# Adaptive-modulation column sums during the first MLP: reduction moved from the vector engine to the scalar engine, with a new semaphore and scratch view

A Trainium2 kernel in raw Bass, reviewed for correctness before it was run.

## The reference

~~~python
import math
import jax, jax.numpy as jnp
from jax import lax
import numpy as np
D_MODEL = 2048
BATCH = 1
SEQ = 256
DEPTH = 2
N_MIXERS = 2
N_A_LAYERS = (DEPTH + 1) // 2
N_B_LAYERS = DEPTH // 2
DA_HEAD_DIM = 128
DA_HEADS = D_MODEL // (2 * DA_HEAD_DIM)
SW_HEAD_DIM = 64
SW_HEADS = D_MODEL // SW_HEAD_DIM
SW_KV_HEADS = SW_HEADS // 8
SW_GROUP = SW_HEADS // SW_KV_HEADS
SW_QKV_WIDTH = (SW_HEADS + 2 * SW_KV_HEADS) * SW_HEAD_DIM
WINDOW = 128
Q_BLOCK = 128
D_FF = 4 * D_MODEL
ROPE_THETA = 10000.0
LN_EPS = 1e-5
ALPHA = (2 * DEPTH) ** 0.25
BETA = (8 * DEPTH) ** -0.25
N_MOD = 6
kernel_name = "hybrid_diffattn_swa_sink_deepnorm_adaln"
def rope_tables(seq, dim):
    inv = 1.0 / (ROPE_THETA ** (jnp.arange(0, dim, 2, dtype=jnp.float32) / dim))
    ang = jnp.arange(seq, dtype=jnp.float32)[:, None] * inv[None, :]
    return jnp.cos(ang), jnp.sin(ang)
def apply_rope(x, cos, sin):
    bshape = (x.shape[1],) + (1,) * (x.ndim - 3) + (cos.shape[-1],)
    cs = cos.reshape(bshape).astype(x.dtype)
    sn = sin.reshape(bshape).astype(x.dtype)
    x1, x2 = jnp.split(x, 2, axis=-1)
    return jnp.concatenate([x1 * cs - x2 * sn, x2 * cs + x1 * sn], axis=-1)
def layer_norm(x, g, b):
    xf = x.astype(jnp.float32)
    mu = jnp.mean(xf, axis=-1, keepdims=True)
    var = jnp.mean(jnp.square(xf - mu), axis=-1, keepdims=True)
    y = (xf - mu) * lax.rsqrt(var + LN_EPS)
    return (y * g.astype(jnp.float32) + b.astype(jnp.float32)).astype(x.dtype)
def diff_attention(h, w_qkv, w_o, lq1, lk1, lq2, lk2, subln_g, layer_idx, cos, sin):
    B, S, _ = h.shape
    H, d = DA_HEADS, DA_HEAD_DIM
    q, k, v = jnp.split(h @ w_qkv, 3, axis=-1)
    q = apply_rope(q.reshape(B, S, 2 * H, d), cos, sin) * (d ** -0.5)
    k = apply_rope(k.reshape(B, S, 2 * H, d), cos, sin)
    v = v.reshape(B, S, H, 2 * d)
    lam_init = 0.8 - 0.6 * math.exp(-0.3 * layer_idx)
    f32 = jnp.float32
    lam = (jnp.exp(jnp.sum(lq1.astype(f32) * lk1.astype(f32)))
           - jnp.exp(jnp.sum(lq2.astype(f32) * lk2.astype(f32))) + lam_init)
    nb = S // Q_BLOCK
    q_blocks = q.reshape(B, nb, Q_BLOCK, 2 * H, d).transpose(1, 0, 2, 3, 4)
    kpos = jnp.arange(S)
    def block(args):
        qb, n = args
        s = jnp.einsum('bqhd,bkhd->bhqk', qb, k).astype(f32)
        qpos = n * Q_BLOCK + jnp.arange(Q_BLOCK)
        s = jnp.where(kpos[None, :] <= qpos[:, None], s, -jnp.inf)
        p = jax.nn.softmax(s, axis=-1).reshape(B, H, 2, Q_BLOCK, S)
        a = (p[:, :, 0] - lam * p[:, :, 1]).astype(v.dtype)
        return jnp.einsum('bhqk,bkhe->bqhe', a, v)
    o = lax.map(block, (q_blocks, jnp.arange(nb)))
    o = o.transpose(1, 0, 2, 3, 4).reshape(B, S, H, 2 * d)
    of = o.astype(f32)
    of = of * lax.rsqrt(jnp.mean(of * of, axis=-1, keepdims=True) + LN_EPS)
    o = (of * subln_g.astype(f32) * (1.0 - lam_init)).astype(h.dtype)
    return o.reshape(B, S, H * 2 * d) @ w_o
def sliding_window_attention(h, w_qkv, b_qkv, sinks, w_o, b_o, cos, sin):
    B, S, _ = h.shape
    H, KV, G, d = SW_HEADS, SW_KV_HEADS, SW_GROUP, SW_HEAD_DIM
    qkv = h @ w_qkv + b_qkv
    q = qkv[..., :H * d].reshape(B, S, KV, G, d)
    k = qkv[..., H * d:(H + KV) * d].reshape(B, S, KV, d)
    v = qkv[..., (H + KV) * d:].reshape(B, S, KV, d)
    q = apply_rope(q, cos, sin) * (d ** -0.5)
    k = apply_rope(k, cos, sin)
    nb = S // Q_BLOCK
    qb = q.reshape(B, nb, Q_BLOCK, KV, G, d)
    kb = k.reshape(B, nb, Q_BLOCK, KV, d)
    vb = v.reshape(B, nb, Q_BLOCK, KV, d)
    pad = ((0, 0), (1, 0), (0, 0), (0, 0), (0, 0))
    kw = jnp.concatenate([jnp.pad(kb, pad)[:, :-1], kb], axis=2)
    vw = jnp.concatenate([jnp.pad(vb, pad)[:, :-1], vb], axis=2)
    f32 = jnp.float32
    s = jnp.einsum('bnqkgd,bnjkd->bnkgqj', qb, kw).astype(f32)
    blk = jnp.arange(nb)[:, None]
    qpos = blk * Q_BLOCK + jnp.arange(Q_BLOCK)[None, :]
    kpos = blk * Q_BLOCK - Q_BLOCK + jnp.arange(2 * Q_BLOCK)[None, :]
    diff = qpos[:, :, None] - kpos[:, None, :]
    valid = (diff >= 0) & (diff < WINDOW) & (kpos[:, None, :] >= 0)
    s = jnp.where(valid[None, :, None, None], s, -jnp.inf)
    sink = sinks.astype(f32).reshape(1, 1, KV, G, 1, 1)
    m = jnp.maximum(jnp.max(s, axis=-1, keepdims=True), sink)
    e = jnp.exp(s - m)
    p = e / (jnp.sum(e, axis=-1, keepdims=True) + jnp.exp(sink - m))
    o = jnp.einsum('bnkgqj,bnjkd->bnqkgd', p.astype(v.dtype), vw)
    return o.reshape(B, S, H * d) @ w_o + b_o
def squared_relu_mlp(h, w_up, w_down):
    return jnp.square(jax.nn.relu(h @ w_up)) @ w_down
def setup_inputs(seed: int = 0) -> dict:
    key = jax.random.key(seed)
    ks = jax.random.split(key, 24)
    f32 = jnp.float32
    def nrm(k, shape, s):
        return jax.random.normal(k, shape, f32) * s
    D = D_MODEL
    return {
        "x": nrm(ks[0], (BATCH, SEQ, D), 1.0),
        "c": nrm(ks[1], (BATCH, D), 1.0),
        "w_ada": nrm(ks[2], (DEPTH, D, N_MOD * D), 0.2 * D ** -0.5),
        "b_ada": nrm(ks[3], (DEPTH, N_MOD * D), 0.02),
        "ln_mix_g": 1.0 + nrm(ks[4], (DEPTH, D), 0.02),
        "ln_mix_b": nrm(ks[5], (DEPTH, D), 0.02),
        "ln_mlp_g": 1.0 + nrm(ks[6], (DEPTH, D), 0.02),
        "ln_mlp_b": nrm(ks[7], (DEPTH, D), 0.02),
        "w_up": nrm(ks[8], (DEPTH, D, D_FF), D ** -0.5),
        "w_down": nrm(ks[9], (DEPTH, D_FF, D), BETA * D_FF ** -0.5),
        "a_w_qkv": nrm(ks[10], (N_A_LAYERS, D, 3 * D), D ** -0.5),
        "a_w_o": nrm(ks[11], (N_A_LAYERS, D, D), BETA * D ** -0.5),
        "a_lambda_q1": nrm(ks[12], (N_A_LAYERS, DA_HEAD_DIM), 0.1),
        "a_lambda_k1": nrm(ks[13], (N_A_LAYERS, DA_HEAD_DIM), 0.1),
        "a_lambda_q2": nrm(ks[14], (N_A_LAYERS, DA_HEAD_DIM), 0.1),
        "a_lambda_k2": nrm(ks[15], (N_A_LAYERS, DA_HEAD_DIM), 0.1),
        "a_subln_g": 1.0 + nrm(ks[16], (N_A_LAYERS, 2 * DA_HEAD_DIM), 0.02),
        "b_w_qkv": nrm(ks[17], (N_B_LAYERS, D, SW_QKV_WIDTH), D ** -0.5),
        "b_b_qkv": nrm(ks[18], (N_B_LAYERS, SW_QKV_WIDTH), 0.02),
        "b_sinks": nrm(ks[19], (N_B_LAYERS, SW_HEADS), 0.5),
        "b_w_o": nrm(ks[20], (N_B_LAYERS, D, D), BETA * D ** -0.5),
        "b_b_o": nrm(ks[21], (N_B_LAYERS, D), 0.02),
    }
def reference(x, c, w_ada, b_ada, ln_mix_g, ln_mix_b, ln_mlp_g, ln_mlp_b, w_up, w_down,
              a_w_qkv, a_w_o, a_lambda_q1, a_lambda_k1, a_lambda_q2, a_lambda_k2, a_subln_g,
              b_w_qkv, b_b_qkv, b_sinks, b_w_o, b_b_o):
    S = x.shape[1]
    cos_a, sin_a = rope_tables(S, DA_HEAD_DIM)
    cos_b, sin_b = rope_tables(S, SW_HEAD_DIM)
    c_act = jax.nn.silu(c)
    for i in range(DEPTH):
        mod = (c_act @ w_ada[i] + b_ada[i])[:, None, :]
        sh_a, sc_a, g_a, sh_m, sc_m, g_m = jnp.split(mod, N_MOD, axis=-1)
        h = x * (1.0 + sc_a) + sh_a
        if i % N_MIXERS == 0:
            j = i // N_MIXERS
            y = diff_attention(h, a_w_qkv[j], a_w_o[j], a_lambda_q1[j], a_lambda_k1[j],
                               a_lambda_q2[j], a_lambda_k2[j], a_subln_g[j], i, cos_a, sin_a)
        else:
            j = i // N_MIXERS
            y = sliding_window_attention(h, b_w_qkv[j], b_b_qkv[j], b_sinks[j], b_w_o[j],
                                         b_b_o[j], cos_b, sin_b)
        x = layer_norm(ALPHA * x + (1.0 + g_a) * y, ln_mix_g[i], ln_mix_b[i])
        h = x * (1.0 + sc_m) + sh_m
        y = squared_relu_mlp(h, w_up[i], w_down[i])
        x = layer_norm(ALPHA * x + (1.0 + g_m) * y, ln_mlp_g[i], ln_mlp_b[i])
    return x
_drawn_inputs = setup_inputs
def setup_inputs(seed=0):
    import zlib
    import numpy as np
    out = dict(_drawn_inputs(seed))
    spreads = {}
    factors = {'a_lambda_q2': 3.091,
     'a_lambda_k2': 3.1,
     'a_subln_g': 22.42,
     'b_b_qkv': 7.227,
     'b_sinks': 8.0,
     'b_b_o': 3.819}
    for name, (base, spread) in spreads.items():
        noise = np.random.default_rng([zlib.crc32(name.encode()), seed]).standard_normal(out[name].shape)
        drawn = base * np.exp(spread * noise) if base else spread * noise
        out[name] = __import__('jax').numpy.asarray(drawn.astype(out[name].dtype))
    for name, factor in factors.items():
        out[name] = (out[name] * factor).astype(out[name].dtype)
    return out
~~~

## The kernel before

This version passed the check below.

Parts that the change does not touch are left out, as marked.

~~~python
import math
from contextlib import ExitStack
import numpy as np
import concourse.bass as bass
from concourse import mybir
F32 = mybir.dt.float32
F32R = mybir.dt.float32r
BF16 = mybir.dt.bfloat16
ALU = mybir.AluOpType
ACT = mybir.ActivationFunctionType
AX_X = mybir.AxisListType.X
ds = bass.ds
P = 128
D = 2048
S = 256
NT = S // P
DEPTH = 2
KT = D // P
NC = 512
NCH = D // NC
SUB = 8
SPLITS = 6
Q = 4
RAW = 5
DFF = 4 * D
QUARTERS = DFF // D
HA, DHA = 8, 128
HB, DHB, KVB = 32, 64, 4
THETA = 10000.0
EPS = 1e-5
ALPHA = (2 * DEPTH) ** 0.25
LAM_INIT = 0.8 - 0.6 * math.exp(-0.3 * 0)
SCALE_A = DHA ** -0.5
SCALE_B = DHB ** -0.5
ADA_W = 1024
ADA_SLOTS = 4
PRE = 4 * KT
PRE_SLOTS = 12
PE_PIECES = [2, 6, 10] + [KT * j + n for j in (1, 2, 3) for n in (4, 6)]
BY_PE = len(PE_PIECES)
def pre_subtile(s):
    return s // 2 % 2, 2 * (s // 4) + s % 2
def pe_pieces(n):
    return sum(p < n for p in PE_PIECES)
MASKED = -1e30
ON_CHIP = (0, 1)
BY_SCALAR = (0,)
T0_FIRST = 2
T0_B = T0_FIRST + 16 + (0 if 0 in ON_CHIP else 4 * QUARTERS)
CHUNKS = [(0, 0), (0, 1), (1, 0), (1, 1), (0, 2), (1, 2), (0, 3), (1, 3)]
HALF = 4
TAIL = 2
FIRST_ADA = [6, 7]
MOD = {(0, "a"): 0, (0, "m"): 2, (1, "a"): 4, (1, "m"): 6}
MLP_ADA = {0: [], 1: [5], 2: [1, 5], 4: [1, 3, 5, 7], 5: [0, 1, 3, 5, 7], 6: [0, 1, 3, 5, 6, 7],
           7: [0, 1, 3, 4, 5, 6, 7], 8: [0, 1, 2, 3, 4, 5, 6, 7]}
MLP_PIECES = (4 * [4] + [7, 8, 7, 8] + 2 * (4 * [6] + [7, 8, 8, 8]) + 4 * [6] + 3 * [4],
              [(i + 1) * 32 // 28 - i * 32 // 28 for i in range(28)] + 3 * [0])
ADA_A = {0: [], 2: [4, 5], 4: [1, 3, 5, 7], 5: [0, 1, 2, 5, 6], 6: [0, 1, 2, 4, 6, 7], 7: [0, 1, 2, 4, 5, 6, 7],
         8: [0, 1, 2, 3, 4, 5, 6, 7]}
PIECES_A = [0, 2, 7, 7, 8, 8, 8, 7, 7, 7, 6, 7, 8, 7, 5, 2]
UNITS_A = 2 * HA
S_BASE = (UNITS_A, 0)
LEAD = (-4, -1, 2, 5)
FIRST_LEAD = (1, 4, 7, 10)
UNIT_AT = {24 * (u // 4 + 1) + (FIRST_LEAD if u < 4 else LEAD)[u % 4]: u for u in range(UNITS_A)}
PAIRED = [(0, 0), (0, 1), (1, 0), (1, 1), (0, 2), (1, 2), (0, 3), (1, 3)]
PAIRED_SUB = [(j, n) for j in range(2) for n in range(4)] + [(0, 4), (0, 5), (1, 4), (1, 5), (0, 6), (1, 6), (0, 7), (1, 7)]
PAIRED_RAW = [(0, 0), (0, 1), (1, 0), (1, 1), (2, 0), (3, 0), (2, 1), (3, 1)]
PAIRED_SECOND = (13, 54)
def raw_order(b):
    return PAIRED_RAW if b in PAIRED_SECOND else [(n // 2, n % 2) for n in range(8)]
def raw_place(b, n):
# ... lines 74 to 78 left out
UNITS_B = HB
UNIT_AT_B = {8 * (50 + i) + 3 + k: 8 * i + k for i in range(NCH) for k in range(8)}
MLP_HALVES = (12, 2)
MLP_GATE = (8, 0)
READY = 6
def mlp_pieces(layer, b):
    return MLP_ADA[MLP_PIECES[layer][b]]
def mlp_sum(layer, b):
    before, after = sum(MLP_PIECES[layer][:b - 1]) // KT, sum(MLP_PIECES[layer][:b]) // KT
    return before if b > 0 and after > before else None
class Count:
    def __init__(self):
        self.n = 0
    def at(self, plus=0, times=1, over=1):
        return ((self.n // over) + plus) * times
class State:
    def __init__(self):
        self.block = Count()
        self.ada = Count()
        self.t0 = Count()
        self.t1 = Count()
        self.rope = Count()
        self.up = Count()
        self.turned = Count()
        self.bc = [0, 0]
        self.bc_units = [0, 0]
        self.h = 0
        self.affine = 0
        self.steps = 0
def trunk(nc, x_in, c_in, w_ada, b_ada, ln_mix_g, ln_mix_b, ln_mlp_g, ln_mlp_b, w_up, w_down,
          a_w_qkv, a_w_o, a_lambda_q1, a_lambda_k1, a_lambda_q2, a_lambda_k2, a_subln_g,
          b_w_qkv, b_b_qkv, b_sinks, b_w_o, b_b_o, ident_in, mask_in, rope_a_in, rope_b_in, out):
    with ExitStack() as ctx:
        place = [-(-nc.sbuf_base // 32) * 32]
        def sb(name, shape, dt=F32, at=None):
            if at is None:
                at = place[0]
                place[0] += -(-int(np.prod(shape[1:])) * 4 // 32) * 32
            return nc.alloc_sbuf_tensor_at(name, shape, dt, offset=at)
        def sem(name):
            return ctx.enter_context(nc.semaphore(name))
        raw_at = place[0]
        raw = sb("raw", [P, RAW, 4, NC])
        w_hi = sb("w_hi", [P, SPLITS, 2, NC], F32R)
        w_lo = sb("w_lo", [P, RAW, 4, NC], F32R, at=raw_at)
        h_hi = sb("h_hi", [P, KT, S], F32R)
        h_lo = sb("h_lo", [P, KT, S], F32R)
        f_at = place[0]
        f_hi = sb("f_hi", [P, KT, S], F32R)
# ... lines 128 to 137 left out
        ones = sb("ones", [P, P])
        mask32 = sb("mask32", [P, 2 * P + 1])
        mask = sb("mask", [P, 2 * P + 1], BF16)
        not_first = sb("not_first", [P, 1])
        ident16 = sb("ident16", [P, P], BF16)
        rope_a = sb("rope_a", [P, NT, 3, DHA // 2])
        rope_b = sb("rope_b", [P, NT, 3, DHB // 2])
        cvec = sb("cvec", [P, P])
        zeros = sb("zeros", [P, 8])
        lnvec = sb("lnvec", [P, 4, DEPTH, KT])
        bvec = sb("bvec", [P, DEPTH * 6 * KT])
        mod = sb("mod", [P, 8 * KT])
        s1 = sb("s1", [P, KT])
        s2 = sb("s2", [P, KT])
        stats = sb("stats", [P, NT, NCH, 6])
        mv = sb("mv", [P, NT, 2])
        rstd = sb("rstd", [P, 4])
        nmr = sb("nmr", [P, NT])
        minus_half = sb("minus_half", [P, 4])
        lam = sb("lam", [P, 8])
        sink = sb("sink", [P, HB])
        small = sb("small", [P, 2, 8, 4])
        gsub = sb("gsub", [P, 2])
        R, RR, SQ = work[:, 0], work[:, 1], work[:, 2]
        def up_rows(tile):
            return tile.rearrange("p t n -> p (t n)")
        def by_feature(rows, c):
            return rows.rearrange("p (t m c e) -> p c t m e", t=NT, m=4, c=4)[:, c]
        def by_token(rows, a):
            return rows.rearrange("p (m t a q) -> p a t m q", m=4, t=NT, a=4)[:, a]
        def rows32(tile, i):
            return tile[32 * i:32 * i + 32]
        flat = y.rearrange("p t d -> p (t d)")
        def ada_pre(slot):
            return ada_f[:, slot] if slot < 8 else flat[:, (slot - 8) * ADA_W:(slot - 7) * ADA_W]
        q_a = flat[:, 0:1024].rearrange("p (k s) -> p k s", s=S)
        k_a = flat[:, 1024:2048].rearrange("p (k s) -> p k s", s=S)
        v_a = flat[:, 2048:3072].rearrange("p (t n) -> p t n", t=NT)
        p_a = flat[:, 3072:3584].rearrange("p (h k) -> p h k", h=2)
        a_a = flat[:, 3584:3840]
        at_a = flat[:, 3840:4096]
        on_a = R[:, 0, 0:2 * P]
        junk = R[:, 0, 2 * P:4 * P]
        wflat = work.rearrange("p w t n -> p (w t n)")
        q_b = [flat[:, 1024 * i:1024 * (i + 1)].rearrange("p (k s) -> p k s", s=S) for i in range(2)]
        k_b = flat[:, 2048:4096].rearrange("p (a k s) -> p a k s", a=2, s=S)
        p_b = [wflat[:, 512 * i:512 * i + 512].rearrange("p (h k) -> p h k", h=2) for i in range(2)]
        kk = wflat[:, 0:1024].rearrange("p (t g a e) -> p t g a e", t=NT, g=KVB, a=2)
        v_b = wflat[:, 1024:2560].rearrange("p (i g e) -> p i g e", i=3, g=KVB)
# ... lines 187 to 190 left out
        pair = ctx.enter_context(nc.psum_tensor("pair", [P, 2, NT, NC], F32))
        turn = ctx.enter_context(nc.psum_tensor("turn", [P, 2, 2 * NC], F32))
# ... lines 193 to 202 left out
        T = [turn[:, 0].rearrange("p (k s) -> p k s", s=S), turn[:, 1].rearrange("p (k s) -> p k s", s=S)]
# ... lines 204 to 240 left out
        silu_e = sem("silu_e")
        lam_in = sem("lam_in")
        silu_ready = sem("silu_ready")
        x_loaded = [sem(f"x_loaded{i}") for i in range(NCH)]
        x_affine = sem("x_affine")
        centered = sem("centered")
        stored = sem("stored")
        slots = {}
        for name in ("s0", "s1", "a0", "a1", "pv", "ot"):
            slots[name] = (sem(name + "_full"), sem(name + "_free"))
        nb_ready = sem("nb_ready")
        a_ready = sem("a_ready")
        et_ready = sem("et_ready")
        ssq_ready = sem("ssq_ready")
        orstd_ready = sem("orstd_ready")
        oh_ready = sem("oh_ready")
        den_ready = sem("den_ready")
        y_clear = sem("y_clear")
        kz_ready = sem("kz_ready")
        vb_ready = sem("vb_ready")
        v_placed = sem("v_placed")
        kv_bias_arrived = sem("kv_bias_arrived")
        up_blocks = sem("up_blocks")
        up_moved = sem("up_moved")
        up_hi_ready = sem("up_hi_ready")
        def bank(c):
            return turn[:, (c % 4) // 2, (c % 2) * NC:(c % 2 + 1) * NC].rearrange("p (k s) -> p k s", s=P)
        def scaled(c):
            return work[:, 1 + (c % 4) // 2, c % 2].rearrange("p (k s) -> p k s", s=P)
        def chunk(tile):
            return tile.rearrange("p t n -> p (t n)").rearrange("p (k s) -> p k s", s=S)
        def wait(eng, s, value):
            if not (isinstance(value, int) and value <= 0):
                eng.wait_ge(s, value)
        def span(start, n):
            return slice(start, start + n)
        def w_rows(w, row, col):
            return w[span(row, 4 * P), span(col, NC)].rearrange("(k p) n -> p k n", p=P)
        def ada_src(layer, part, half, kt):
            col = part * D + half * ADA_W
            return w_ada[layer, kt * P:(kt + 1) * P, span(col, ADA_W)]
        block = ctx.enter_context(nc.Block())
        @block.sync
        def _(sp):
            st = State()
            def load_ada(src):
                a = st.ada
                if a.n >= PRE + ADA_SLOTS:
                    sp.wait_ge(ada_added, a.at(1))
# ... lines 290 to 304 left out
            def load_raw(quarter, src):
                if quarter >= RAW:
                    sp.wait_ge(used, raw_used(quarter - RAW))
                slot = quarter % RAW
                sp.dma_start(raw[:, slot], src).then_inc(raw_arrived[slot], 16)
            def load_half(v, q):
                load_raw(Q * v + q, w_rows(a_w_qkv[0], (2 * v + q // 2) * 4 * P, q % 2 * D))
# ... lines 312 to 354 left out
            sp.dma_start(mask32[:], mask_in).then_inc(loads, 16)
            sp.dma_start(rope_a[:], rope_a_in.rearrange("(t p) c f -> p t c f", p=P)).then_inc(loads, 16)
            sp.dma_start(rope_b[:], rope_b_in.rearrange("(t p) c f -> p t c f", p=P)).then_inc(loads, 16)
            load_pre(10)
# ... lines 359 to 362 left out
            st.block.n += 2
            def qkv_a(col):
                return lambda q: w_rows(a_w_qkv[0], q * 4 * P, col)
            for i in range(2, 12):
# ... lines 367 to 406 left out
        def _(act):
            st = State()
            def split_hi(n):
                b = st.block
                slot, k = raw_place(b.n, n)
                act.wait_ge(raw_arrived[slot], 16 * ((Q * b.n + raw_order(b.n)[n][0]) // RAW + 1))
                act.wait_ge(used, b.at(0, SUB) + n + 1)
                act.activation(w_hi[:, (b.n * SUB + n) % SPLITS], raw[:, slot, k:k + 2],
                               ACT.Copy).then_inc(hi_ready, 1)
            def block_done(b):
                act.wait_ge(used, (b + 1) * SUB + SPLITS)
# ... lines 418 to 430 left out
            def up_relu(b, pp):
                block_done(b)
                wait(act, t_full[0], st.t0.at())
                act.activation(R, pair[:, pp], ACT.Relu).then_inc(evacuated, 1)
            def up_square(j):
                def run():
                    act.wait_ge(t_full[0], st.t0.at(1))
                    wait(act, f_ready, st.up.at())
                    act.activation(SQ.rearrange("p t n -> p (t n)"), turn[:, 0], ACT.Square)
                    act.activation(f_hi[:, 4 * j:4 * j + 4], T[0], ACT.Square).then_inc(t_free[0], 1)
                    st.t0.n += 1
                    st.up.n += 1
                return run
            def up_move(first, last):
                def run():
                    act.wait_ge(up_blocks, st.turned.n + 1)
                    for i in range(first, last):
                        a, c = i // 4, i % 4
                        ins = act.activation(by_token(rows32(up_rows(RR), c), a),
                                             by_feature(rows32(turn[:, 0], a), c), ACT.Copy)
                    if last == 16:
                        ins.then_inc(up_moved, 1)
                return run
            def up_square_there(j):
                def run():
                    st.turned.n += 1
                    act.wait_ge(up_moved, st.turned.n)
                    wait(act, f_ready, st.up.at())
                    act.activation(SQ.rearrange("p t n -> p (t n)"), up_rows(RR), ACT.Square)
                    act.activation(f_hi[:, 4 * j:4 * j + 4], chunk(RR), ACT.Square).then_inc(up_hi_ready, 1)
                    st.up.n += 1
                return run
            def turned_half(dst, t, scale):
                def run():
                    act.wait_ge(t_full[0], st.t0.at(1))
                    act.activation(dst[:, :, t * P:(t + 1) * P], T_a, ACT.Copy, scale=scale).then_inc(t_free[0], 1)
                    st.t0.n += 1
                return run
            def turned_pair(dst, b, t, scale):
                def run():
                    act.wait_ge(t_full[0], st.t0.at(1))
                    act.activation(dst[:, :, t * P:(t + 1) * P],
                                   pair[:, (b + 1) % 2, t].rearrange("p (k s) -> p k s", s=P), ACT.Copy,
                                   scale=scale).then_inc(t_free[0], 1)
                    st.t0.n += 1
                return run
            def k_turned(t):
                def run():
                    wait(act, y_clear, 2)
                    act.wait_ge(t_full[0], st.t0.at(1))
                    src = pair[:, 0, t].rearrange("p (k s) -> p k s", s=P)
                    for a in range(2):
                        rows = slice(a * DHB, (a + 1) * DHB)
                        last = act.activation(k_b[rows, a, :, t * P:(t + 1) * P], src[rows], ACT.Copy)
                    last.then_inc(t_free[0], 1)
                    st.t0.n += 1
                return run
# ... lines 488 to 494 left out
            def v_copy(b, pp):
                block_done(b)
                act.activation(v_a, pair[:, pp], ACT.Copy).then_inc(evacuated, 1)
            def load_bc(slot, *rows):
                wait(act, bc_free[slot], st.bc[slot])
                for i, (row, n) in enumerate(rows):
                    dst = bc[:, slot].rearrange("p a n -> p (a n)")[:, NC * i:NC * i + n]
                    act.dma_start(dst, row.partition_broadcast(P)).then_inc(bc_arrived[slot], 16)
                st.bc[slot] += 1
            def load_gate_bias(layer, part, half):
# ... lines 505 to 516 left out
            def first_hi(j):
                for part in range(2):
                    k = span(4 * j + 2 * part, 2)
                    act.wait_ge(x_taken, 2 * j + part + 1)
                    act.activation(h_hi[:, k], chunk(work[:, 1 + j % 2])[:, span(2 * part, 2)],
                                   ACT.Copy).then_inc(h_hi_ready, 1)
            def xn(t, j):
                act.activation(x[:, t, j * NC:(j + 1) * NC], x[:, t, j * NC:(j + 1) * NC], ACT.Identity,
                               bias=nmr[:, t:t + 1], scale=rstd[:, t:t + 1]).then_inc(xn_ready, 1)
            def norm(site, base):
                def xn_chunk(c):
                    xn(*CHUNKS[c])
                def scale(c):
# ... lines 530 to 532 left out
                    for i in range(4):
                        k = 4 * j + i
                        ins = act.activation(scaled(c)[:, i], bank(c)[:, i], ACT.Identity,
                                             bias=s2[:, k:k + 1], scale=s1[:, k:k + 1])
                    ins.then_inc(chunk_scaled, 1)
                load_affine(0)()
                load_affine(1)()
# ... lines 540 to 568 left out
            act.activation(RR[0:KT, 0, 0:P], R[0:KT, 0, 0:P], ACT.Exp, scale=-1.0).then_inc(silu_e, 1)
            act.wait_ge(t_full[0], 1)
            act.activation(cvec[:], turn[:, 0, 0:P], ACT.Copy).then_inc(t_free[0], 1)
            act.wait_ge(t_full[0], 2)
            act.activation(lnvec[:].rearrange("p a l k -> p (a l k)"), turn[:, 0, P:2 * P], ACT.Copy)
            act.activation(bvec[:].rearrange("p (l k) -> p l k", l=DEPTH), turn[:, 0, 2 * P:4 * P].rearrange("p (l k) -> p l k", l=DEPTH)[:, :, 0:6 * KT],
                           ACT.Copy).then_inc(t_free[0], 1)
            st.t0.n += T0_FIRST
            block_(n1=1)
# ... lines 578 to 591 left out
            def attend(m):
                def exps(u):
# ... lines 594 to 600 left out
                    last.then_inc(slots["s0"][1], 1)
                def turned(u):
                    n = (u % 2 + 1) * P
                    act.wait_ge(slots["a0"][0], u + 1)
                    wait(act, slots["pv"][0], u)
                    act.activation(at_a[:, 0:n], turned_a[:, 0:n], ACT.Copy).then_inc(slots["a0"][1], 1)
                def square(u):
                    act.wait_ge(slots["pv"][0], u + 1)
                    wait(act, ssq_ready, u)
                    wait(act, orstd_ready, u - 1)
                    act.activation(junk, values_a, ACT.Square, scale=1 / 16,
                                   accum_out=small[:, u % 2, 4, 0:1]).then_inc(ssq_ready, 1)
                def normed(u):
                    act.wait_ge(orstd_ready, u + 1)
# ... lines 615 to 628 left out
                if m - 8 in UNIT_AT:
                    square(UNIT_AT[m - 8])
                if m - 7 in UNIT_AT:
                    turned(UNIT_AT[m - 7])
                if m - 5 in UNIT_AT:
                    exps(UNIT_AT[m - 5])
            for i in range(2, 12):
                hk = {0: load_gate_bias(0, 2, i // 2 - 1)} if i in (2, 4) else {}
                for t in range(NT if i % 3 and i > 2 else 0):
                    hk[6 + t] = turned_half(*((q_a, t, SCALE_A) if i % 3 == 1 else (k_a, t, 1.0)))
                for t in range(NT if i in (2, 3) else 0):
                    hk[(4 + t, 1 + 2 * t)[i - 2]] = turned_half((q_a, k_a)[i - 2], t, (SCALE_A, 1.0)[i - 2])
                block_(before=v_copy if i % 3 == 0 else None, at=3, hooks=hk, beside=attend)
            block_(before=v_copy, at=3, beside=attend)
            block_(beside=attend)
            for j in range(2, NCH):
                block_(beside=attend)
            def mlp(layer, site, base):
                norm(site, base)
                block_(n0=READY)
                halves, gate_at = MLP_HALVES[layer], MLP_GATE[layer]
                for b in range(8 * QUARTERS - 1):
                    i = b % 8
                    hk = {6: load_affine(b + 1)} if b in (1, 2) else {}
                    for half in range(2):
                        if mlp_sum(layer, b + 2) == gate_at + half:
                            hk[0] = load_gate_bias(layer, 5, half)
                    if layer == 1 and b == 8 * QUARTERS - 3:
                        hk[0] = load_last_rows
                    if layer in ON_CHIP:
                        if i < 4 and layer in BY_SCALAR:
                            hk[3], hk[4] = up_move(0, 8), up_move(8, 16)
                        if i < 4:
                            hk[5] = up_square_there(i)
                        block_(before=up_relu if i < 4 else None, hooks=hk, at=2)
                        continue
                    block_(before=up_relu if i < 4 else None, later=(4, up_square(i)) if i < 4 else None, hooks=hk)
            ln_rows["now"] = (ln_mix_g[0], ln_mix_b[0])
            mlp(0, 1, 20)
            ln_rows["now"] = (ln_mlp_g[0], ln_mlp_b[0])
            norm(2, 28)
            def load_qkv_bias(j):
                return lambda: load_bc(0, (b_b_qkv[0, j * NC:(j + 1) * NC], NC))
            def load_kv_bias():
                act.wait_ge(h_ready, 36)
                act.dma_start(kv_bias, b_b_qkv[0, 4 * NC:5 * NC].partition_broadcast(P)).then_inc(kv_bias_arrived, 16)
            block_(n0=READY, hooks={6: load_kv_bias})
            def load_gate_bias_b(half):
                col = 2 * D + half * ADA_W
# ... lines 678 to 680 left out
            def attend_b(m):
                def exps(u):
# ... lines 683 to 690 left out
                    last.then_inc(slots[f"s{u % 2}"][1], 1)
                def turned(u):
                    n = (u % 2 + 1) * P
                    act.wait_ge(slots["a0"][0], UNITS_A + u + 1)
                    act.wait_ge(slots["pv"][0], UNITS_A + u)
                    act.activation(et_b[:, :, 0:n], turned_b[:, :, 0:n], ACT.Copy).then_inc(slots["a0"][1], 1)
                def hi(u):
                    act.wait_ge(slots["pv"][0], UNITS_A + u + 1)
                    i, k, rows, qt, q = unit_b(u)
                    act.activation(f_hi[rows, span(4 * i + k, 2), q], values_b[rows], ACT.Copy).then_inc(oh_ready, 1)
                if m - 5 in UNIT_AT_B:
                    exps(UNIT_AT_B[m - 5])
# ... lines 703 to 723 left out
        def _(dve):
            st = State()
            def link(ins):
                st.steps += 1
                ins.then_inc(step, 1)
                dve.wait_ge(step, st.steps)
            def split_lo(n):
# ... lines 731 to 735 left out
            def pre_tile():
# ... lines 737 to 744 left out
                else:
                    dve.wait_ge(ada_added, ADA_SLOTS + BY_PE + n - pe_pieces(n))
                    ins = dve.scalar_tensor_tensor(dst, src, cvec[:, n % KT:n % KT + 1], dst, ALU.mult, ALU.add)
                ins.then_inc(ada_added, 1)
            def ada_tile():
                a = st.ada
# ... lines 751 to 755 left out
                else:
                    dve.wait_ge(ada_added, a.at(ADA_SLOTS))
                    ins = dve.scalar_tensor_tensor(acc[:, half], src, cvec[:, kt:kt + 1],
                                                   acc[:, half], ALU.mult, ALU.add)
                ins.then_inc(ada_added, 1)
                a.n += 1
            def pre_out(j):
                at = slice(4 * j, 4 * j + 4)
                to, bias = (v[:, 0:2 * KT].rearrange("p (a k) -> p a k", a=2)[:, :, at] for v in (mod, bvec))
                dve.wait_ge(t_full[1], st.t1.at(1))
                dve.tensor_tensor(to, turn[:, 1, span(j % 2 * NC, 8)].rearrange("p (a k) -> p a k", a=2), bias,
                                  ALU.add).then_inc(t_free[1], 1)
                st.t1.n += 1
                dve.wait_ge(t_free[1], st.t1.at())
                link(dve.tensor_scalar(s1[:, at], mod[:, KT + 4 * j:KT + 4 * j + 4], 1.0, None, ALU.add))
            def mod_out(layer, part, slot, half, at=1):
                def run():
                    dve.wait_ge(t_full[1], st.t1.at(1))
                    dve.tensor_tensor(mod[:, span(slot * KT + half * 8, 8)], turn[:, at, 0:8],
                                      bvec[:, span(layer * 6 * KT + part * KT + half * 8, 8)],
                                      ALU.add).then_inc(t_free[1], 1)
                    st.t1.n += 1
                return run
            def mod_turned(layer, part, slot, half):
                def run():
                    at = mod[:, span(slot * KT + half * 8, 8)]
                    dve.wait_ge(t_full[1], st.t1.at(1))
                    link(dve.tensor_reduce(at, turn[:, 1].rearrange("p (k s) -> p k s", s=P), AX_X, ALU.add))
                    dve.tensor_tensor(at, at, bvec[:, span(layer * 6 * KT + part * KT + half * 8, 8)],
                                      ALU.add).then_inc(t_free[1], 1)
                    st.t1.n += 1
                return run
            def gate_part(half, k):
                def run():
                    if k == 0:
                        bc_wait(half, 1)
                    dve.wait_ge(t_full[1], st.t1.at(1))
                    dve.scalar_tensor_tensor(gate[:, half * ADA_W + k * NC:half * ADA_W + (k + 1) * NC],
                                             turn[:, 0, 0:NC], 1.0, bc[:, half, k], ALU.add,
                                             ALU.add).then_inc(t_free[1], 1)
                    st.t1.n += 1
                    if k == 1:
                        dve.wait_ge(t_free[1], st.t1.at())
                        dve.sem_inc(bc_free[half], 1)
                return run
            def gate_out(half, slot=None):
                def run():
                    sl = half if slot is None else slot
                    bc_wait(sl, 1)
                    dve.wait_ge(t_full[1], st.t1.at(1))
                    dve.scalar_tensor_tensor(gate[:, half * ADA_W:(half + 1) * ADA_W], turn[:, 1], 1.0,
                                             bc[:, sl].rearrange("p a n -> p (a n)"),
                                             ALU.add, ALU.add).then_inc(t_free[1], 1)
                    st.t1.n += 1
                    dve.wait_ge(t_free[1], st.t1.at())
                    dve.sem_inc(bc_free[sl], 1)
                return run
            def bc_wait(slot, rows):
                st.bc_units[slot] += 16 * rows
                dve.wait_ge(bc_arrived[slot], st.bc_units[slot])
            def block_done(b):
                dve.wait_ge(used, (b + 1) * SUB + SPLITS)
# ... lines 818 to 844 left out
            def up_turn(b, pp):
                dve.wait_ge(evacuated, b + 3)
                dve.transpose(turn[:, 0], up_rows(R)).then_inc(up_blocks, 1)
            def up_turn_half(first):
                for i in range(first, first + 8):
# ... lines 850 to 857 left out
            def up_rest(j):
                def run():
                    st.turned.n += 1
                    dve.wait_ge(up_hi_ready, st.turned.n)
                    dve.tensor_tensor(f_lo[:, 4 * j:4 * j + 4], chunk(SQ), f_hi[:, 4 * j:4 * j + 4].bitcast(F32),
                                      ALU.subtract).then_inc(f_ready, 1)
# ... lines 864 to 917 left out
            J = NCH - 1
# ... lines 919 to 930 left out
            def tail(site, t):
# ... lines 932 to 940 left out
                else:
                    ins.then_inc(evacuated, 1)
                    dve.wait_ge(evacuated, b + 3)
                link(dve.tensor_tensor(x[at], x[at], y[at], ALU.add))
# ... lines 945 to 953 left out
            def rope_qk(b, pp, done=None):
# ... lines 955 to 959 left out
                src, sq = (t.rearrange("p t (h a e) -> p t h a e", a=2, e=half) for t in (pair[:, pp], SQ))
                dve.wait_ge(t_full[0], 2 * st.rope.n + T0_FIRST)
                dve.tensor_tensor(RR.rearrange("p t (h e) -> p t h e", e=half),
                                  pair[:, pp].rearrange("p t (h e) -> p t h e", e=half), tab(rope_a, 0, 8, half),
# ... lines 964 to 970 left out
            def kv_bias_add(b, pp):
# ... lines 972 to 974 left out
                dve.wait_ge(evacuated, b + 3)
            def q_bias_add(b, pp, turned):
                block_done(b)
                bc_wait(0, 1)
                dve.wait_ge(t_full[0], turned)
                dve.tensor_tensor(R_b, pair[:, pp], over_t(bc[:, 0, 0]), ALU.add).then_inc(evacuated, 1)
                dve.wait_ge(evacuated, b + 3)
# ... lines 982 to 1001 left out
            def rope_k(b, pp):
# ... lines 1003 to 1006 left out
                for a in range(2):
                    ins = dve.tensor_tensor(kk[:, :, :, a],
                                            R_b[:, :, 0:KVB * DHB].rearrange("p t (g e) -> p t g e", g=KVB),
                                            SQ_b[:, :, 0:KVB * DHB].rearrange("p t (g e) -> p t g e", g=KVB), ALU.add)
                ins.then_inc(kz_ready, 1)
            def first_u(j):
                dve.wait_ge(x_turned, j + 1)
                if j >= 2:
                    dve.wait_ge(first_ready, 2 * j - 2)
                for i in range(4):
# ... lines 1017 to 1019 left out
                    if i % 2 == 1:
                        ins.then_inc(x_taken, 1)
            def first_lo(j, part):
                k = span(4 * j + 2 * part, 2)
# ... lines 1024 to 1026 left out
            def coefficients(site, layer, g):
                k = 2 * site
                dve.wait_ge(t_free[1], st.t1.at())
                scale, shift = mod[:, (k + 1) * KT:(k + 2) * KT], mod[:, k * KT:(k + 1) * KT]
                link(dve.scalar_tensor_tensor(s1[:], scale, 1.0, lnvec[:, g, layer], ALU.add, ALU.mult))
# ... lines 1032 to 1091 left out
            def lambda_dots():
# ... lines 1093 to 1095 left out
                link(dve.tensor_tensor(prod, quad[:, :, 0], quad[:, :, 1], ALU.mult))
                dve.tensor_reduce(lam[:, 0:2], prod, AX_X, ALU.add).then_inc(lam_in, 1)
            def constants():
                dve.wait_ge(loads, 16 * 3)
# ... lines 1100 to 1134 left out
            def attend(m):
                def row_max(u):
# ... lines 1137 to 1140 left out
                    dve.tensor_reduce(small[:, u % 2, 1, 0:2], scores_a.rearrange("p (h k) -> p h k", h=2)[:, :, 0:nk],
                                      AX_X, ALU.max, negate=True).then_inc(nb_ready, 1)
                def combine(u):
                    nk = (u % 2 + 1) * P
# ... lines 1145 to 1154 left out
                def lo(u):
                    j, qt = u // 2, u % 2
                    dve.wait_ge(oh_ready, u + 1)
                    for e in range(2):
                        at = (slice(None), 2 * j + e, slice(qt * P, (qt + 1) * P))
                        ins = dve.scalar_tensor_tensor(f_lo[at], turned_a[:, e * P:(e + 1) * P], gsub[:, e:e + 1],
                                                       f_hi[at].bitcast(F32), ALU.mult, ALU.subtract)
                    ins.then_inc(h_ready, 1)
                if m - 11 in UNIT_AT:
                    lo(UNIT_AT[m - 11])
# ... lines 1165 to 1266 left out
        def _(pool):
            st = State()
            def link(ins):
                st.steps += 1
                ins.then_inc(pstep, 1)
                pool.wait_ge(pstep, st.steps)
            def power(out_, in_, s):
# ... lines 1274 to 1294 left out
            for a in range(2):
                ins = pool.memset(k_b[(1 - a) * DHB:(2 - a) * DHB, a], 0.0)
            ins.then_inc(y_clear, 1)
            site(3)
            pool.wait_ge(h_ready, 76)
# ... lines 1300 to 1302 left out
        def _(pe):
            st = State()
            tcount = (st.t0, st.t1)
            def turn_tile(i, src):
                wait(pe, t_free[i], tcount[i].at())
                for k in range(4):
                    for t in range(NT):
                        mm = pe.transpose(T[i][:, k, t * P:(t + 1) * P], src[:, t, k * P:(k + 1) * P], ident[:])
                mm.then_inc(t_full[i], 1)
                tcount[i].n += 1
            def mod_sum(at=1):
                pe.wait_ge(ada_added, st.ada.at(KT + ADA_SLOTS))
                wait(pe, t_free[1], st.t1.at())
                if at == 0:
                    pe.wait_ge(t_free[0], st.t0.at())
                half = (st.ada.n // KT) % 2
                for k in range(8):
                    mm = pe.matmul(turn[:, at, k:k + 1], acc[:, half, k * P:(k + 1) * P], ones[:, 0:1],
                                   start=True, stop=True)
                mm.then_inc(t_full[1], 1)
                st.ada.n += KT
                st.t1.n += 1
            def mod_turn():
                pe.wait_ge(ada_added, st.ada.at(KT + ADA_SLOTS))
                wait(pe, t_free[1], st.t1.at())
                half = (st.ada.n // KT) % 2
                for k in range(8):
                    mm = pe.transpose(turn[:, 1, k * P:(k + 1) * P], acc[:, half, k * P:(k + 1) * P], ident[:])
                mm.then_inc(t_full[1], 1)
                st.ada.n += KT
                st.t1.n += 1
            def gate_sum():
                pe.wait_ge(ada_added, st.ada.at(KT + ADA_SLOTS))
                wait(pe, t_free[1], st.t1.at())
                half = (st.ada.n // KT) % 2
                for k in range(2):
                    mm = pe.matmul(turn[:, 1, k * NC:(k + 1) * NC], ones[:], acc[:, half, k * NC:(k + 1) * NC],
                                   start=True, stop=True)
                mm.then_inc(t_full[1], 1)
                st.ada.n += KT
                st.t1.n += 1
# ... lines 1344 to 1705 left out
_INS = ['x', 'c', 'w_ada', 'b_ada', 'ln_mix_g', 'ln_mix_b', 'ln_mlp_g', 'ln_mlp_b', 'w_up', 'w_down',
# ... lines 1707 to 1719 left out
def kernel(**inputs):
# ... lines 1721 to 1724 left out
    for name in _INS:
        a = np.ascontiguousarray(inputs[name])
        arrays[f"in_{name}_dram"] = a
        args.append(nc.dram_tensor(f"in_{name}_dram", a.shape, mybir.dt.from_np(a.dtype), kind="ExternalInput").ap())
    for name, a in shape_constants().items():
        arrays[f"const_{name}_dram"] = a
        args.append(nc.dram_tensor(f"const_{name}_dram", a.shape, F32, kind="ExternalInput").ap())
    args.append(nc.dram_tensor("out_0_dram", (1, S, D), F32, kind="ExternalOutput").ap())
# ... lines 1733 to 1736 left out
~~~

## The change

During layer 0's MLP, the eight modulation halves for layer 1 are transposed into `turn[:, 1]` by `mod_turn` and must be summed along each 128-wide row. The change takes that 1024-element reduction off the busy vector engine. The scalar engine now does it as eight Copy activations with `accum_out` going straight into `mod`, and writes the unwanted elementwise output to the dead RoPE table. The vector engine then only adds the bias, after a new `mod_summed` semaphore.

~~~diff
--- before.py
+++ after.py
@@ -45,8 +45,9 @@
 MASKED = -1e30
 ON_CHIP = (0, 1)
 BY_SCALAR = (0,)
 T0_FIRST = 2
+T1_MLP = 12
 T0_B = T0_FIRST + 16 + (0 if 0 in ON_CHIP else 4 * QUARTERS)
 CHUNKS = [(0, 0), (0, 1), (1, 0), (1, 1), (0, 2), (1, 2), (0, 3), (1, 3)]
 HALF = 4
 TAIL = 2
@@ -99,8 +100,9 @@
         self.t1 = Count()
         self.rope = Count()
         self.up = Count()
         self.turned = Count()
+        self.summed = Count()
         self.bc = [0, 0]
         self.bc_units = [0, 0]
         self.h = 0
         self.affine = 0
@@ -158,8 +160,9 @@
         sink = sb("sink", [P, HB])
         small = sb("small", [P, 2, 8, 4])
         gsub = sb("gsub", [P, 2])
         R, RR, SQ = work[:, 0], work[:, 1], work[:, 2]
+        sum_junk = rope_a[:, 0, 0:2].rearrange("p c f -> p (c f)")
         def up_rows(tile):
             return tile.rearrange("p t n -> p (t n)")
         def by_feature(rows, c):
             return rows.rearrange("p (t m c e) -> p c t m e", t=NT, m=4, c=4)[:, c]
@@ -261,8 +264,9 @@
         v_placed = sem("v_placed")
         kv_bias_arrived = sem("kv_bias_arrived")
         up_blocks = sem("up_blocks")
         up_moved = sem("up_moved")
+        mod_summed = sem("mod_summed")
         up_hi_ready = sem("up_hi_ready")
         def bank(c):
             return turn[:, (c % 4) // 2, (c % 2) * NC:(c % 2 + 1) * NC].rearrange("p (k s) -> p k s", s=P)
         def scaled(c):
@@ -459,8 +463,17 @@
                     act.activation(SQ.rearrange("p t n -> p (t n)"), up_rows(RR), ACT.Square)
                     act.activation(f_hi[:, 4 * j:4 * j + 4], chunk(RR), ACT.Square).then_inc(up_hi_ready, 1)
                     st.up.n += 1
                 return run
+            def mod_rows(turned, slot, half):
+                def run():
+                    act.wait_ge(t_full[1], turned)
+                    for k in range(8):
+                        col = slot * KT + half * 8 + k
+                        ins = act.activation(sum_junk, turn[:, 1, span(k * P, P)], ACT.Copy,
+                                             accum_out=mod[:, col:col + 1])
+                    ins.then_inc(mod_summed, 1)
+                return run
             def turned_half(dst, t, scale):
                 def run():
                     act.wait_ge(t_full[0], st.t0.at(1))
                     act.activation(dst[:, :, t * P:(t + 1) * P], T_a, ACT.Copy, scale=scale).then_inc(t_free[0], 1)
@@ -649,8 +662,14 @@
                 halves, gate_at = MLP_HALVES[layer], MLP_GATE[layer]
                 for b in range(8 * QUARTERS - 1):
                     i = b % 8
                     hk = {6: load_affine(b + 1)} if b in (1, 2) else {}
+                    k = mlp_sum(layer, b)
+                    if k is not None and k < gate_at:
+                        late = hk.get(6)
+                        hk[6] = mod_rows(T1_MLP + k + 1, 4 + k // 2, k % 2)
+                        if late:
+                            hk[7] = late
                     for half in range(2):
                         if mlp_sum(layer, b + 2) == gate_at + half:
                             hk[0] = load_gate_bias(layer, 5, half)
                     if layer == 1 and b == 8 * QUARTERS - 3:
@@ -778,10 +797,10 @@
                 return run
             def mod_turned(layer, part, slot, half):
                 def run():
                     at = mod[:, span(slot * KT + half * 8, 8)]
-                    dve.wait_ge(t_full[1], st.t1.at(1))
-                    link(dve.tensor_reduce(at, turn[:, 1].rearrange("p (k s) -> p k s", s=P), AX_X, ALU.add))
+                    st.summed.n += 1
+                    dve.wait_ge(mod_summed, st.summed.n)
                     dve.tensor_tensor(at, at, bvec[:, span(layer * 6 * KT + part * KT + half * 8, 8)],
                                       ALU.add).then_inc(t_free[1], 1)
                     st.t1.n += 1
                 return run
~~~

## The check

The check is the build for the chip, then a run in the instruction-level simulator with its race detector on. The run must end, and the outputs must be finite and agree with the reference within bounds. The ways it can end:

A. it passes
B. a data race: two accesses to the same memory (SBUF, PSUM or DRAM) that nothing orders, a PSUM bank conflict among them
C. a semaphore race: a wait that different increments can meet, or an increment or clear that is not ordered with a wait and can change what the wait sees
D. deadlock or hang: instructions wait on each other for ever, whether the build finds the cycle, the simulator stops, or the run times out
E. NaN or inf turns up in an output or on the way
F. wrong values: finite, but they differ from the reference by more than the check allows
G. a read of memory that was never written or still holds another tile's data, or an access out of bounds
H. the build refuses the kernel: no space, an operand or instruction that the hardware rules do not allow, or a check of the builder such as low-precision accumulation
I. the chip stops the program with an error

## The review, before the run

**Which trips run.** The running totals of `MLP_PIECES[0]` are 4, 8, 12, 16, 23, 31, 38, 46, 52, 58, 64, 70, 77, 85, 93, 101, 107, 113, 119, 125, 132, and so on.
- `mlp_sum(0, b)` therefore gives k = 0..7 at b = 4, 7, 9, 11, 14, 16, 18, 21.
- Gates k = 8 and 9 follow at b = 23 and 25.
- `k < gate_at` admits exactly eight ACT calls in layer 0, and none in layer 1, where `gate_at` is 0.
- `st.summed` should then count 1..8 on the vector side, provided `mod_turned` is used only for these eight halves. Its call sites are not shown.

**`T1_MLP = 12`.** Earlier `t_full[1]` increments are four that `pre_out` waits for. `PIECES_A` sums to 96, which is six halves. The two gate halves through `gate_part` give 2 each, and the four mod halves through `mod_out` give 1 each. 4 + 4 + 4 = 12, so `T1_MLP + k + 1` is right on that reading.

**`turn[:, 1]`.** PE writes it and ACT reads it after `t_full[1]`. DVE waits for `mod_summed`, and its bias add increments `t_free[1]`. The next `mod_turn` waits for `t_free[1]`. No two engines touch these two banks unordered, and the DVE no longer reads them in this path.

**`mod`.** Each activation writes its own column. `mod_summed` on the last one orders all eight before the in-place bias add, in the same style as `up_move`, which signals only on its last copy. Slots 4..7 match `MOD[(1, "a")]` and `MOD[(1, "m")]`. `coefficients` still waits for `t_free[1]`.

**`accum_out`.** `square` already uses it without clearing its target, so it overwrites. The sums are fp32.

**`sum_junk` shape and lifetime.** `rope_a[:, 0, 0:2]` is 2 × 64 = 128 columns, matching a 128-column source. The table's last readers are the layer 0 rope instructions on DVE, ordered long before the MLP through PE and ACT waits. Calls k and k+1 are also ordered: ACT's `mod_summed`, DVE's `t_free[1]`, PE's `t_full[1]`, then ACT again.

**`sum_junk` inside one call.** This place deserves the least trust. The loop issues eight activations, each with destination `sum_junk`, and nothing stands between them:

`ins = act.activation(sum_junk, turn[:, 1, span(k * P, P)], ACT.Copy, accum_out=...)`

Only the eighth carries an increment, and ACT never waits for one of its own writes to land. Activations k and k+1 both write the same 512 bytes per partition with no semaphore between them.

The old kernel treats this exact case differently. `square(u)` writes the scratch `junk` and first does `wait(act, ssq_ready, u)`, a wait on ACT's own previous square. The two parities of `small` are already protected by `wait(act, orstd_ready, u - 1)`, so the self-wait is not needed for them. The visible reuses of R, SQ and `at_a` on one engine are ordered through another engine.

The data in `sum_junk` is never read, so the values would be right. A detector that asks for a semaphore between same-engine writes reports a write-after-write race here at k = 0. The Trainium skill's VectorE page ("VectorE: DVE Perf Modes") warns that program order on one engine does not by itself make a dependency safe. It shows this for reads after writes, so the write-after-write case remains an inference from `square`.

**Deadlock.** ACT at hook 6 waits for PE, and DVE now waits for ACT. Splits of the preceding block are already out by then, so PE can reach `mod_turn` unless its position is after sub-tile 6. The DVE hook must also come after the `up_turn` that ACT's hook 3 needs at b = 9, 11, 16, 18. Those positions are not shown. The old affine load at hook 6 occurs only at b = 1 and 2, so it never collides.

**Build.** One more semaphore and no new SBUF. Copy with `accum_out` is the only new operand form.

Chances: A 0.28, B 0.58, C 0.02, D 0.07, E 0.005, F 0.02, G 0.005, H 0.02, I 0.00.

Forecast: B

## The result

The version failed with a data race.

~~~text
RaceCondition: Single-core race (core 0)
WRITE(rope_a_70) without proper synchronization with prior op WRITE(rope_a_70) which is Activation instruction #455, but this WRITE is only synchronized with Activation instructions through #450.
Prior Instruction I-2620 : ACT Activation wait:S[t1_full]>=13 out=[dt.float32@rope_a_70_set:[[384, 128], [1, 128]], dt.float32@mod_76_set+64:[[128, 128], [1, 1]]] in=[dt.float32@turn_set+1024:[[2048, 128], [1, 128]], 0, 1, 0] func=ActivationFunctionType.Copy 
Current Instruction I-2621 : ACT Activation out=[dt.float32@rope_a_70_set:[[384, 128], [1, 128]], dt.float32@mod_76_set+65:[[128, 128], [1, 1]]] in=[dt.float32@turn_set+1152:[[2048, 128], [1, 128]], 0, 1, 0] func=ActivationFunctionType.Copy 
~~~

## The repair

A later version passed the same check. Against the failing version:

~~~diff
--- before.py
+++ after.py
@@ -155,19 +155,19 @@
         mv = sb("mv", [P, NT, 2])
         rstd = sb("rstd", [P, 4])
         nmr = sb("nmr", [P, NT])
         minus_half = sb("minus_half", [P, 4])
         lam = sb("lam", [P, 8])
         sink = sb("sink", [P, HB])
         small = sb("small", [P, 2, 8, 4])
         gsub = sb("gsub", [P, 2])
         R, RR, SQ = work[:, 0], work[:, 1], work[:, 2]
-        sum_junk = rope_a[:, 0, 0:2].rearrange("p c f -> p (c f)")
+        sum_junk = gate[:, 0:ADA_W].rearrange("p (k s) -> p k s", s=P)
         def up_rows(tile):
             return tile.rearrange("p t n -> p (t n)")
         def by_feature(rows, c):
             return rows.rearrange("p (t m c e) -> p c t m e", t=NT, m=4, c=4)[:, c]
         def by_token(rows, a):
             return rows.rearrange("p (m t a q) -> p a t m q", m=4, t=NT, a=4)[:, a]
         def rows32(tile, i):
             return tile[32 * i:32 * i + 32]
         flat = y.rearrange("p t d -> p (t d)")
@@ -463,19 +463,19 @@
                     act.activation(SQ.rearrange("p t n -> p (t n)"), up_rows(RR), ACT.Square)
                     act.activation(f_hi[:, 4 * j:4 * j + 4], chunk(RR), ACT.Square).then_inc(up_hi_ready, 1)
                     st.up.n += 1
                 return run
             def mod_rows(turned, slot, half):
                 def run():
                     act.wait_ge(t_full[1], turned)
                     for k in range(8):
                         col = slot * KT + half * 8 + k
-                        ins = act.activation(sum_junk, turn[:, 1, span(k * P, P)], ACT.Copy,
+                        ins = act.activation(sum_junk[:, k], turn[:, 1, span(k * P, P)], ACT.Copy,
                                              accum_out=mod[:, col:col + 1])
                     ins.then_inc(mod_summed, 1)
                 return run
             def turned_half(dst, t, scale):
                 def run():
                     act.wait_ge(t_full[0], st.t0.at(1))
                     act.activation(dst[:, :, t * P:(t + 1) * P], T_a, ACT.Copy, scale=scale).then_inc(t_free[0], 1)
                     st.t0.n += 1
                 return run
~~~

## Which parts matter

Each of these was run through the same check:

- only the part of the repair at lines 164 to 164 (from `sum_junk = rope_a[:, 0, 0:2].rearrange("p c f -> p (c f)")`) of the failing version: was refused by the build ("AssertionError: activation free size mismatch: AP[0] has 1024 elements per partition, AP[1] has 128 elements per partition /   line 686, in _: mlp(0, 1, 20) /   line 682, in mlp: block_(before=up_relu if i < 4 else None, hooks=hk, at=2)")
- only the part of the repair at lines 472 to 472 (from `ins = act.activation(sum_junk, turn[:, 1, span(k * P, P)], ACT.Copy,`) of the failing version: was refused by the build ("AssertionError: activation free size mismatch: AP[0] has 1 elements per partition, AP[1] has 128 elements per partition /   line 686, in _: mlp(0, 1, 20) /   line 682, in mlp: block_(before=up_relu if i < 4 else None, hooks=hk, at=2)")

## Why

The fault is the scratch destination in the loop of `mod_rows`:

`sum_junk = rope_a[:, 0, 0:2].rearrange("p c f -> p (c f)")`

`ins = act.activation(sum_junk, turn[:, 1, span(k * P, P)], ACT.Copy, accum_out=mod[:, col:col + 1])`

`sum_junk` is one strip of 2 × 64 = 128 columns. All eight activations of a call write that whole strip. Only the last one carries `.then_inc(mod_summed, 1)`, and the scalar engine waits once, before the loop, on `t_full[1]`. So between activation k and activation k + 1 nothing shows that the first write has landed.

The message can be counted out to one place.
- The prior instruction waits for `S[t1_full]>=13`. The call passes `T1_MLP + k + 1`, which is 12 + 0 + 1, so this is the first half.
- Its accumulator output is at `mod` + 64. With `slot` = 4 and `half` = 0, `col` is 4 · 16 + 0 = 64, so the inner k is 0. Its source, `turn` + 1024, is the first 128 columns of `turn[:, 1]`.
- The current instruction writes `mod` + 65 and reads `turn` + 1152, so the inner k is 1. It has no wait.
- Both write `rope_a` at the same address with pattern `[[384, 128], [1, 128]]`.

The pair is the first two activations of the first call. The detector says the second is ordered only behind scalar-engine instructions through #450, while the first is #455. Which instruction #450 is cannot be told from what is printed. Program order on one engine did not count as synchronisation.

The neighbouring `square` shows the form that passed. It also writes a scratch, `junk`, but first does `wait(act, ssq_ready, u)`, a wait on the scalar engine's own previous square.

The repair gives each of the eight activations its own 128 columns. `sum_junk[:, k]` in the loop is what separates the destinations. The new view, `gate[:, 0:ADA_W].rearrange("p (k s) -> p k s", s=P)`, supplies the room: 8 × 128 = 1024 columns are needed, and `rope_a` has only 2 × 3 × 64 = 384 per partition.

The partial runs show that neither line stands alone. The new view with the old index is refused, 1024 elements against 128. The new index on the old view is refused, 1 element against 128. Neither half reached the simulator, so they show that the two lines depend on each other and say nothing more about the race.

Across calls the same column group is written again. That is ordered by `mod_summed` to the vector engine, `t_free[1]` to the tensor engine, and `t_full[1]` back to the scalar engine. By `MLP_GATE`, `gate` is next filled after these eight halves, at `mlp_sum` 8 and 9, though the call sites are not shown. Its earlier readers are in lines left out; the repaired version passing the check is the evidence that they are ordered.

This removes the overlapping write; it does not hide it. `mod_summed`, `T1_MLP`, `summed` and the hook placement are unchanged by the repair, so they did not have to change for the check to pass. Giving each activation an increment and waiting for it before the next one, as `square` does, should also order the writes (not run).

## On a chip

Harm to the result on a chip is unlikely: nothing in the code shown reads the strip after these writes (`rope_qk` reads `rope_a` for layer 0's attention, before the MLP), so the order of two dead writes does not matter, and each sum goes to its own column of `mod`. The Trainium skill's page "PSUM — Partial Sum Buffer" also calls the ScalarE queue strict FIFO, though it does not state that consecutive writes land in order. This rests on the code and that page; nothing was run on a chip.

## The review in hindsight

The review chose B and named the cause, the buffer and the first place. The deciding step was to look inside one call and not only across calls: "Only the eighth carries an increment, and ACT never waits for one of its own writes to land."

It then used the old kernel as evidence of what the detector demands. It worked out that `wait(act, orstd_ready, u - 1)` already protects the two parities of `small`, so `wait(act, ssq_ready, u)` is not needed for them. That turned a suspicion about dead data into a forecast, and the message confirmed it for a write after a write.

The wait of 13 in the message only repeats the code's `T1_MLP + 0 + 1`; the count of 12 is supported by the repaired version, which keeps the constant and passed. The deadlock doubt was left open because the hook positions are in lines left out; the repaired version, with the same hooks, passed.

One small flaw is that "k" names both the half and the inner column, so "a write-after-write race here at k = 0" leaves the reader to work out that the pair is inner columns 0 and 1 of half 0.

## What to carry to other kernels

When a reduction uses `accum_out`, treat the unwanted elementwise output as a real write. If a loop sends several such outputs to one scratch, give each its own slice, or find a semaphore wait that covers the earlier write, or an explicit drain, between them; the detector here flagged two writes by the same engine even though nothing read the data. Check also that the scratch has room for the separate slices, and that later reuse of a slice and every other user of that buffer are ordered with these writes. The build here refused an activation whose destination and source differ in size per partition.
